# A change to a kernel

A Trainium2 kernel in raw Bass. Each change is traced through the code before it is run; then its result is given, and at the end why.

## The inputs

From the reference program:

~~~python
D_MODEL = 1024
BATCH = 1
SEQ = 256
DEPTH = 2
CHUNK = 64
N_META = 16
N_MIXERS = 2
EPS = 1e-6
GLA_HEADS = 4
GLA_KEY = D_MODEL // 2
GLA_DK = GLA_KEY // GLA_HEADS
GLA_DV = D_MODEL // GLA_HEADS
GLA_GATE_RANK = 16
GLA_TAU = 16.0
GLA_IN = 2 * GLA_KEY + 2 * D_MODEL
ATT_HEADS = 8
ATT_HEAD_DIM = D_MODEL // ATT_HEADS
KV_LATENT = 256
IDX_HEADS = 8
IDX_DIM = 64
TOPK_MAX = 256
Q_BLOCK = 128
DSA_IN = ATT_HEADS * ATT_HEAD_DIM + KV_LATENT + IDX_HEADS * IDX_DIM + IDX_DIM + IDX_HEADS
REL_BUCKETS = 32
REL_MAX_DIST = 128
D_FF = -(-(8 * D_MODEL) // (3 * 256)) * 256
N_GLA = (DEPTH + 1) // 2
N_DSA = DEPTH // 2
PAD = Q_BLOCK - N_META
N_A_LAYERS = DEPTH // 2
N_B_LAYERS = DEPTH - N_A_LAYERS
RMS_EPS = 1e-6
GN_EPS = 1e-5
ROPE_THETA = 10000.0
MASK_VALUE = -1e30
RET_HEADS = 4
RET_QK_DIM = D_MODEL // RET_HEADS
RET_V_DIM = 2 * D_MODEL // RET_HEADS
RET_IN = 2 * RET_HEADS * RET_QK_DIM + 2 * RET_HEADS * RET_V_DIM
MLA_HEADS = 8
MLA_NOPE = 128
MLA_ROPE = 64
def setup_inputs(seed=0):
    out = dict(first_inputs(seed))
    for name, value in second_inputs(seed + 1).items():
        if name != "x":
            out[name + "_2"] = value
    return out
def setup_inputs(seed=0):
    import zlib
    import numpy as np
    out = dict(_drawn_inputs(seed))
    spreads = {}
    factors = {'dsa_g_kv': 3.716,
     'norm_mix_g_2': 4.569,
     'norm_ffn_g_2': 4.986,
     'ret_gn_g_2': 8.0,
     'mla_norm_kv_g_2': 8.0,
     'mla_kv_a_norm_g_2': 8.0,
     'mla_q_a_norm_g_2': 8.0,
     'final_g_2': 2.783}
    for name, (base, spread) in spreads.items():
        noise = np.random.default_rng([zlib.crc32(name.encode()), seed]).standard_normal(out[name].shape)
        drawn = base * np.exp(spread * noise) if base else spread * noise
        out[name] = __import__('jax').numpy.asarray(drawn.astype(out[name].dtype))
    for name, factor in factors.items():
        out[name] = (out[name] * factor).astype(out[name].dtype)
    return out
~~~

## The kernel

This version passes the check below. Parts that the changes do not touch are left out, as marked.

~~~python
from contextlib import ExitStack
import numpy as np
import concourse.bass as bass
from concourse import mybir
F32 = mybir.dt.float32
F32R = mybir.dt.float32r
ALU = mybir.AluOpType
ACT = mybir.ActivationFunctionType
AX = mybir.AxisListType.X
P = 128
T = 272
NM = 16
TQ = 256
D = 1024
KC = 8
# ... lines 16 to 20 left out
NRAW = 3
# ... lines 22 to 27 left out
PAIRED = (1, 3)
# ... lines 29 to 35 left out
C_ID, C_COSR, C_SINR, C_COSM, C_SINM, C_SCAN, C_END = 0, 128, 400, 672, 944, 1216, 1488
# ... lines 37 to 42 left out
    def wait_ge(self, sem, v):
        if v > self.top.get(sem.name, 0):
            self.top[sem.name] = v
            self.e.wait_ge(sem, v)
class Banks:
    def __init__(self, banks, s_full, sems):
        self.banks, self.s_full, self.sems = banks, s_full, sems
        self.at, self.by, self.value, self.filled = {}, [], [], {}
        self.count, self.next = dict.fromkeys(sems, 0), dict.fromkeys(sems, 0)
    def take(self, w, key, by, steps=1):
        n = len(self.by)
        if n >= 4:
            w.wait_ge(self.sems[self.by[n - 4]], self.value[n - 4])
        self.count[by] += steps
        self.at[key] = n
        self.by.append(by)
        self.value.append(self.count[by])
        return self.banks[n % 4]
    def bank(self, key):
        return self.banks[self.at[key] % 4]
    def full(self, key):
        return self.s_full, self.filled[key]
    def emptied(self, key):
        n = self.at[key]
        return self.sems[self.by[n]], self.value[n]
    def empties(self, key, by):
        n = self.at[key]
        self.next[by] += 1
        assert self.by[n] == by and self.value[n] == self.next[by], key
        return self.sems[by]
class Split:
    def __init__(self, pair, s_hi, s_lo, base=0):
        self.pair, self.hi, self.lo = pair, pair[:, 0], pair[:, 1]
        self.s_hi, self.s_lo, self.base = s_hi, s_lo, base
def build(nc, A, out):
    ctx = ExitStack()
    with ctx:
        def sb(name, shape, dt=F32):
            return ctx.enter_context(nc.sbuf_tensor(name, shape, dt))
        def sem(name):
            return ctx.enter_context(nc.semaphore(name))
# ... lines 84 to 90 left out
        cst = sb("cst", [P, C_END])
# ... lines 92 to 94 left out
        eps6, eps5, one, spare = (small[:, i:i + 1] for i in range(4))
# ... lines 96 to 98 left out
        ssq = [sb(f"ssq{i}", [P, T]) for i in range(3)]
        sqt = sb("sqt", [P, 2, T])
        tmps = sb("tmp", [P, 6, T])
        tmp = [tmps[:, i, :] for i in range(6)]
# ... lines 103 to 175 left out
        m_qr = ar(4, TQ)
# ... lines 177 to 242 left out
        def qrope_slab(W, h0):
            def part(r, j):
# ... lines 245 to 306 left out
        units, slab_end, raw_full, filled = [], [], [], [0] * NRAW
# ... lines 308 to 313 left out
        NU = len(units)
        def unit_n(u):
            kc = units[u][2]
            return 8 if kc == "pad" else 6 if kc == "heads" else kc
# ... lines 318 to 332 left out
        s_mm, s_ax = sem("s_mm"), sem("s_ax")
        s_dyl, s_myl, s_dout, s_mout = sem("s_dyl"), sem("s_myl"), sem("s_dout"), sem("s_mout")
        lin = Banks(psum[0:4], s_mm, {"D": sem("s_lin_dve"), "A": sem("s_lin_act"), "do": s_dout, "mo": s_mout})
        aux = Banks(psum[4:8], s_ax, {"D": sem("s_aux_dve"), "A": sem("s_aux_act"), "d": s_dyl, "m": s_myl})
        s_raw = [sem(f"s_raw{i}") for i in range(NRAW)]
        s_hi, s_lo, s_pad = sem("s_hi"), sem("s_lo"), sem("s_pad")
        s_const, s_id, s_tab, s_row0, s_row, s_meta, s_mz, s_tsq, s_tr, s_diag, s_a2 = (
            sem(n) for n in ("s_const", "s_id", "s_tab", "s_row0", "s_row", "s_meta", "s_mz", "s_tsq", "s_tr", "s_diag",
                             "s_a2"))
        s_x = [sem(f"s_x{i}") for i in range(2)]
        s_gx = sem("s_gx")
        s_xh, s_xl, s_sq, s_ssq = ([sem(f"{n}{i}") for i in range(9)] for n in ("s_xh", "s_xl", "s_sq", "s_ssq"))
        s_rbc = sem("s_rbc")
        s_silu, s_prod, s_fh, s_fl, s_gsum, s_half = (
            sem(n) for n in ("s_silu", "s_prod", "s_fh", "s_fl", "s_gsum", "s_half"))
        s_gz, s_gv0, s_gact, s_gdve, s_gkd, s_gsq, s_ginv, s_gO, s_gsilu, s_gmul, s_gyh, s_gyl = (
            sem(n) for n in ("s_gz", "s_gv0", "s_gact", "s_gdve", "s_gkd", "s_gsq", "s_ginv", "s_gO", "s_gsilu",
                             "s_gmul", "s_gyh", "s_gyl"))
        (s_dhot, s_dzero, s_bd, s_bias, s_dki, s_dcs, s_dinv, s_dc, s_dch, s_dcl, s_acc, s_best, s_mask,
         s_bm, s_dmax, s_dexp, s_drc, s_dp, s_dyh) = (
            sem(n) for n in ("s_dhot", "s_dzero", "s_bd", "s_bias", "s_dki", "s_dcs", "s_dinv", "s_dc", "s_dch", "s_dcl",
                             "s_acc", "s_best", "s_mask", "s_bm", "s_dmax", "s_dexp", "s_drc", "s_dp", "s_dyh"))
        (s_rstage, s_rzero, s_metah, s_metasq, s_metal, s_both, s_jr, s_rms, s_fin, s_rcs, s_rrope, s_rsum, s_rsub,
         s_rsq, s_rinv, s_rO, s_rsilu, s_rmul, s_ryh, s_ryl) = (
            sem(n) for n in ("s_rstage", "s_rzero", "s_metah", "s_metasq", "s_metal", "s_both", "s_jr", "s_rms", "s_fin", "s_rcs",
                             "s_rrope", "s_rsum", "s_rsub", "s_rsq", "s_rinv", "s_rO", "s_rsilu",
                             "s_rmul", "s_ryh", "s_ryl"))
        s_dk = [sem(f"s_dk{i}") for i in range(2)]
        (s_mzero, s_xkh, s_xkl, s_mcs, s_kr, s_km, s_ckss, s_ckinv, s_ckn, s_xch, s_xcl, s_cqss, s_cqinv, s_cqn, s_xqh,
# ... lines 362 to 368 stand in the diff
            return Split(aa, s_fh, s_fl, FC * i)
        y_gla = Split(aa, s_gyh, s_gyl)
        y_dsa = Split(aa, s_dyh, s_dyl)
        y_ret = Split(aa, s_ryh, s_ryl)
# ... lines 373 to 377 left out
        unit_end = []
        block = ctx.enter_context(nc.Block())
        @block.tensor
# ... lines 381 to 389 stand in the diff
                w.wait_ge(s_lo, u + 1)
                for j, k in enumerate(ks):
                    w.wait_ge(x.s_hi, x.base + k0 + j + 1)
                    w.wait_ge(x.s_lo, x.base + k0 + j + 1)
                    if pair:
                        e.matmul(ps.rearrange("p (a n) -> p a n", a=2), hi[:, k, :], x.pair[:, :, k0 + j, n0:n1],
                                 start=first and j == 0, stop=False)
                    else:
                        e.matmul(ps[:, 0:n1 - n0], hi[:, k, :], x.hi[:, k0 + j, n0:n1], start=first and j == 0, stop=False)
                        e.matmul(ps[:, 0:n1 - n0], hi[:, k, :], x.lo[:, k0 + j, n0:n1], start=False, stop=False)
                    i = e.matmul(ps[:, 0:n1 - n0], lo[:, k, :], x.hi[:, k0 + j, n0:n1], start=False,
                                 stop=last and j == len(ks) - 1)
                i.then_inc(s_mm, 1)
                n_mm += 1
                if part is None or ks[-1] == unit_n(u) - 1:
                    unit_end.append(n_mm)
            def chunk(key, by, x, n0, n1, k0=0, part=None, pair=False):
# ... lines 407 to 424 stand in the diff
                            lin.filled[key] = n_mm
                        k0 += n
            def rows(stage, x, ks):
                nonlocal n_mm
                u = len(unit_end)
                for j in range(KC):
                    if ks[0] == 0 and j % 2 == 0:
                        lin.take(w, (stage, "sum", j // 2), stage + "o", 2)
                    ps = lin.bank((stage, "sum", j // 2))[:, (j % 2) * TQ:(j % 2) * TQ + TQ]
                    for q, k in enumerate(ks):
# ... lines 435 to 450 left out
            def done(i, key):
# ... lines 452 to 454 left out
                aux.filled[key] = n_ax
            def total(key, by, s_sum, v, buf, n):
                ps = small(key, by)
                w.wait_ge(s_const, 4)
                w.wait_ge(s_sum, v)
                done(e.matmul(ps[:, 0:n], ones[:, :], buf[:, 0:n], start=True, stop=True), key)
            def to_tokens(key, src, s_src, v):
                ps = small(key, "A")
                w.wait_ge(s_src, v)
                for g in range(3):
                    i = e.transpose(ps[:, g * P:(g + 1) * P], src[:, WIN[g]:WIN[g] + P], ident)
# ... lines 466 to 477 stand in the diff
            w.wait_ge(s_id, 16)
            w.wait_ge(s_row0, 16)
            done(e.transpose(ps[:, 0:16], grow[0:16, :], ident[0:16, 0:16]), "gain0")
            for b, (s_in, v) in enumerate(((s_x[0], 16), (s_meta, 16), (s_x[1], 16))):
# ... lines 482 to 484 left out
                for k in range(KC):
                    ring = lin if k < 4 else aux
                    key = ("x", k)
                    ps = ring.take(w, key, "A" if k < 2 else "D") if b == 0 else ring.bank(key)
# ... lines 489 to 515 left out
            def read_state(c):
                w.wait_ge(*lin.emptied(("gq", c)))
                for v in range(2):
                    ps = small(("gO", c, v), "A")
                    for g in range(5):
                        n0, n1 = (0, NM) if g == 0 else (NM + 64 * (g - 1), NM + 64 * g)
# ... lines 522 to 541 left out
            chunk(("gk", 3), "D", x, 0, T)
            for c in range(4):
                chunk(("gq", c), "D", x, 0, T)
            for s in range(16):
                chunk(("gv", s) if s < 8 else ("gr", s - 8), "D", x, 0, T)
# ... lines 547 to 550 left out
                if s in (1, 2):
                    gla_k(2 * s - 2)
                    gla_k(2 * s - 1)
                if 4 <= s < 12 and s % 2 == 0:
# ... lines 555 to 561 stand in the diff
                    ps = small(("b", a), "A")
                    w.wait_ge(s_dhot, 32)
                    done(e.matmul(ps[0:8, 0:T], d_rb, d_hot[:, a, :], start=True, stop=True), ("b", a))
            ffn(0, 0, bias_rows)
            x = norm_x(2)
            def index_head(hd):
                c, m = hd // 2, hd % 2
                w.wait_ge(*lin.emptied(("di", c)))
                w.wait_ge(*lin.emptied("dki"))
# ... lines 571 to 593 left out
            def attended(stage, hd, vt, pt):
# ... lines 595 to 597 left out
                    w.wait_ge(*aux.emptied((stage + "P", hd, b)))
                w.wait_ge(*aux.emptied((stage + "v", hd)))
                for b in range(2):
                    for g in range(b + 2):
# ... lines 602 to 610 stand in the diff
            for b in range(2):
                i = e.transpose(ps[:, b * P:(b + 1) * P], d_wT[:, b * P:(b + 1) * P], ident)
            done(i, "dw8")
            for c in range(4):
                chunk(("di", c), "D", x, NM, T)
# ... lines 616 to 618 left out
                if c == 1:
                    total("dct", "A", s_dcs, 3, ssq[1], T)
            for hd in range(8):
                chunk(("dK", hd), "A", x_c, 0, T, 0, range(2 * (hd % 4), 2 * (hd % 4) + 2))
# ... lines 623 to 670 left out
            def ret_after(s):
                hd, r = s // 8 - 1, s % 8
                if 0 <= hd < 4:
# ... lines 674 to 681 left out
                    if r == 7:
                        total(("rm", hd), "A", s_rsum, 3 * hd + 3, ssq[1], T)
                hd -= 1
                if 0 <= hd < 4 and r == 3:
                    total(("rr", hd), "A", s_rsq, 7 * hd + 7, ssq[2], T)
            def both_totals():
                ps = small("both", "D")
                w.wait_ge(s_const, 4)
                w.wait_ge(s_both, 8)
                done(e.matmul(ps[:, 0:T], ones[:, :], ssq[1][:, :], start=True, stop=True), "both")
                total(("n", 4), "A", s_ssq[4], 13, ssq[0], TQ)
# ... lines 693 to 701 stand in the diff
                if r == 0 and hd > 0:
                    ret_v(4 * hd - 1)
                ret_after(s)
            for c in range(16):
                chunk(("rg", c), "D", x, 0, T)
# ... lines 707 to 709 left out
            wide("r", y_ret, 0, 2)
            ffn(2, 0, lambda t: None)
            x = norm_x(6)
            def mla_v(c):
                to_tokens(("mv", c), tmp[4 + c % 2], *lin.emptied(("mv", c)))
# ... lines 715 to 721 stand in the diff
                    n = NKEY[b]
                    blk = slice(b * P, (b + 1) * P)
# ... lines 724 to 731 stand in the diff
            for c in range(2, 6):
                chunk(("ma", c), "D", x, NM, T)
                if c == 3:
                    total("mct", "A", s_ckss, 7, ssq[1], T)
            for hd in range(8):
                chunk(("mK", hd), "A", x_ck, 0, T)
                if hd >= 1:
                    mla_v(hd - 1)
                chunk(("mv", hd), "A", x_ck, 0, T)
                if hd == 3:
                    total("mqt", "A", s_cqss, 11, ssq[2], TQ)
            for a in range(2):
                chunk(("mr", a, 0), "D", x_cq, NM, T)
# ... lines 745 to 760 left out
            def turn(k):
                for b in range(2):
                    n = 2 * (k // 4) + b
                    key = ("res", n)
                    if n not in outs:
                        outs[n] = small(key, "AD"[n // 2])
                    w.wait_ge(s_hg, k + 1)
                    i = e.transpose(outs[n][:, (k % 4) * P:(k % 4) * P + P], e_hg[:, k, b * P:(b + 1) * P], ident)
# ... lines 769 to 779 stand in the diff
                    for c in range(2):
                        key = (3, "o", 2 * j + c)
                        ps = lin.take(w, key, "D") if p == 0 else lin.bank(key)
                        product(ps, y, NM, T, 8 * p, p == 0, p == 2, None, j < 3)
                        lin.filled[key] = n_mm
# ... lines 785 to 788 left out
            ps = lin.take(w, "fac", "A")
            w.wait_ge(s_ssq[8], 13)
            for b in range(2):
                i = e.matmul(ps[:, b:b + 1], ssq[0][:, b * P:(b + 1) * P], ones[:, 0:1], start=True, stop=True)
            i.then_inc(s_mm, 1)
            n_mm += 1
            lin.filled["fac"] = n_mm
        @block.scalar
        def _(e):
            w = Seen(e)
            u = 0
            def hi():
# ... lines 801 to 805 left out
                if u >= NFIRST:
                    w.wait_ge(s_mm, unit_end[u - NFIRST])
# ... lines 808 to 818 left out
            def wide(stage, parts, i, n0, g):
                table(ACT.Sqrt)
                for j in range(4):
                    for p in range(parts):
                        for c in range(2):
                            hi()
                            if p == parts - 1:
                                k = 2 * j + c
                                x_hi(i, k, n0, g(k), lin.emptied((stage, "o", k)))
# ... lines 828 to 847 left out
            def ffn(f, n0, between):
                n = T - n0
                def silu(c):
                    if f in PAIRED:
                        w.wait_ge(s_gsum, FC * PAIRED.index(f) + c + 1)
# ... lines 853 to 856 left out
                    e.activation(tmp[(2 * c + 1) % 6][:, 0:n], tmp[2 * c % 6][:, 0:n], ACT.Silu).then_inc(s_silu, 1)
                def y_hi(c):
                    w.wait_ge(s_prod, FC * f + c + 1)
                    e.activation(ah[:, c, n0:T], tmp[2 * c % 6][:, 0:n], ACT.Copy).then_inc(s_fh, 1)
# ... lines 861 to 1154 left out
            w.wait_ge(*lin.full((2, "o", KC - 1)))
# ... lines 1156 to 1171 left out
            for hd in range(8):
# ... lines 1173 to 1188 left out
                if hd >= 2:
                    w.wait_ge(*aux.full(("mv", hd - 2)))
                e.activation(tmp[4 + hd % 2][:, :], lin.bank(key)[:, 0:T], ACT.Copy).then_inc(lin.empties(key, "A"), 1)
# ... lines 1192 to 1196 left out
            for t in range(13):
# ... lines 1198 to 1213 left out
                if t < 8:
# ... lines 1215 to 1218 left out
                    e.activation(m_q[t % 3], lin.bank(key)[:, 0:TQ], ACT.Copy).then_inc(lin.empties(key, "A"), 1)
# ... lines 1220 to 1234 left out
            for b in range(2):
                key = ("res", b)
                w.wait_ge(s_fac, 1)
# ... lines 1238 to 1241 left out
        def _(e):
# ... lines 1243 to 1245 left out
            def lo():
                nonlocal u
                if u == NU:
                    return
                w.wait_ge(s_hi, u + 1)
                if u >= NUNIT:
                    w.wait_ge(s_mm, unit_end[u - NUNIT])
                for a, cols in pieces(u):
                    i = e.tensor_tensor(unit_lo(u)[:, :, cols], a, unit_hi(u)[:, :, cols].bitcast(F32), ALU.subtract)
                i.then_inc(s_lo, 1)
                u += 1
            def x_lo(i, k, n0, g):
                w.wait_ge(s_xh[i], k + 1)
                e.scalar_tensor_tensor(xl[:, k, n0:T], h[:, k, n0:T], g, xh[:, k, n0:T].bitcast(F32), ALU.mult,
                                       ALU.subtract).then_inc(s_xl[i], 1)
            def scaled(key, dst, n0=0):
                w.wait_ge(*lin.full(key))
                e.tensor_tensor(dst, lin.bank(key)[:, 0:T - n0], rbc[:, n0:T], ALU.mult).then_inc(lin.empties(key, "D"), 1)
# ... lines 1264 to 1267 left out
            def add_h(stage, k, n0):
                key = (stage, "o", k)
                w.wait_ge(*lin.full(key))
                if stage in PAIRED:
                    ps, t, at = lin.bank(key), tmp[4 + k % 2][:, 0:TQ], 14 * PAIRED.index(stage) + 2 * k
                    if k < 6:
                        e.tensor_reduce(t, ps.rearrange("p (a n) -> p n a", a=2), AX, ALU.add).then_inc(s_half, 1)
# ... lines 1275 to 1277 left out
                    else:
                        e.tensor_tensor(t, ps[:, 0:TQ], rbc[:, NM:T], ALU.mult).then_inc(s_half, 1)
                        w.wait_ge(s_half, 14 * PAIRED.index(stage) + k + 7)
                    e.tensor_tensor(h[:, k, NM:T], h[:, k, NM:T], t, ALU.add).then_inc(lin.empties(key, "D"), 1)
                    return
                e.tensor_tensor(h[:, k, n0:T], h[:, k, n0:T], lin.bank(key)[:, 0:T - n0], ALU.add).then_inc(
                    lin.empties(key, "D"), 1)
            def square(stage, k, i, sq0):
                w.wait_ge(*lin.emptied((stage, "o", k)))
                w.wait_ge(s_ssq[i], 2 * k - 3)
                e.tensor_tensor(sqt[:, k % 2, 0:T - sq0], h[:, k, sq0:T], h[:, k, sq0:T], ALU.mult).then_inc(s_sq[i], 1)
            def rows_h(stage, s_done, i, g):
                lo()
                for j in range(KC // 2):
                    w.wait_ge(*lin.full((stage, "sum", j)))
# ... lines 1293 to 1305 stand in the diff
                    for p in range(parts):
                        for c in range(2):
                            lo()
                            k = 2 * j + c
                            if p == parts - 1 and k < KC - 1:
                                if k:
                                    x_lo(i, k - 1, x0, g(k - 1))
                                    if also:
                                        also(k - 1)
                                add_h(stage, k, n0)
                                if k == 6:
# ... lines 1317 to 1329 stand in the diff
                    w.wait_ge(*lin.full(key))
                    e.tensor_reduce(t, lin.bank(key).rearrange("p (a n) -> p n a", a=2), AX, ALU.add).then_inc(
                        lin.empties(key, "D"), 1)
                    w.wait_ge(*lin.emptied(key))
                def gate(c):
                    t = tmp[2 * c % 6][:, 0:n]
                    if f in PAIRED:
# ... lines 1337 to 1340 left out
                def product(c):
                    t = tmp[2 * c % 6][:, 0:n]
                    w.wait_ge(s_silu, FC * f + c + 1)
                    if f in PAIRED:
                        sums((f, "u", c), t)
                    else:
                        scaled((f, "u", c), t, n0)
                        w.wait_ge(*lin.emptied((f, "u", c)))
                    e.tensor_tensor(t, t, tmp[(2 * c + 1) % 6][:, 0:n], ALU.mult).then_inc(s_prod, 1)
                def y_lo(c):
                    w.wait_ge(s_fh, FC * f + c + 1)
                    e.tensor_tensor(al[:, c, n0:T], tmp[2 * c % 6][:, 0:n], ah[:, c, n0:T].bitcast(F32),
                                    ALU.subtract).then_inc(s_fl, 1)
# ... lines 1354 to 1377 left out
            for k in range(KC):
                ring = lin if k < 4 else aux
                w.wait_ge(s_xh[0], k + 1)
                e.scalar_tensor_tensor(xl[:, k, :], ring.bank(("x", k))[:, P - NM:3 * P], G(gcol["norm_mix"] + k),
                                       xh[:, k, :].bitcast(F32), ALU.mult, ALU.subtract).then_inc(s_xl[0], 1)
# ... lines 1383 to 1396 left out
            def gate(c):
                key = ("z", c)
                w.wait_ge(*aux.full(key))
                e.tensor_scalar(g_za[:, c, :], aux.bank(key)[:, 0:T], G(gcol["gla_b_a"] + c), None, ALU.add).then_inc(
                    aux.empties(key, "D"), 1)
            def state(c):
                S = g_S[c % 3]
                for g in range(5):
# ... lines 1405 to 1410 left out
                        e.tensor_copy(S[:, 0, :], ps[:, 0:256]).then_inc(aux.empties(key, "D"), 1)
                    else:
                        w.wait_ge(s_gact, 6)
                        w.wait_ge(*aux.emptied(("gS", c, g - 1)))
                        e.scalar_tensor_tensor(S[:, g, :], S[:, g - 1, :], g_et[:, c, g:g + 1], ps[:, 0:256], ALU.mult,
                                               ALU.add).then_inc(aux.empties(key, "D"), 1)
# ... lines 1417 to 1439 left out
            e.tensor_tensor(gx[:, 0:KC], gains[:, f0:f0 + KC], gains[:, m0:m0 + KC], ALU.mult).then_inc(s_gx, 1)
            e.tensor_tensor(gx[:, KC:2 * KC], gains[:, f0:f0 + KC], gains[:, f0:f0 + KC], ALU.mult).then_inc(s_gx, 1)
# ... lines 1442 to 1452 left out
            for c in range(4):
                lo()
                if c == 1:
                    w.wait_ge(s_gact, 3)
                    e.scalar_tensor_tensor(g_za, g_za, 0.0, g_zb, ALU.min, ALU.subtract).then_inc(s_gdve, 1)
                    w.wait_ge(s_gdve, 1)
                    w.wait_ge(s_tab, 16)
                    for q in range(4):
                        e.tensor_tensor_scan(g_zb[:, q, :], cst[:, C_SCAN:C_SCAN + T], g_za[:, q, :], 0.0, ALU.mult,
                                             ALU.add).then_inc(s_gdve, 1)
                if c == 2:
                    w.wait_ge(s_gdve, 5)
                    e.tensor_tensor(g_za[:, :, 0:NM], g_zb[:, :, 0:NM], g_zb[:, :, NM - 1:NM].broadcast_to([P, 4, NM]),
                                    ALU.subtract).then_inc(s_gdve, 1)
# ... lines 1467 to 1531 left out
            def y_lo(stage, hd, s_y):
# ... lines 1533 to 1535 left out
                e.tensor_tensor(al[:, hd, NM:T], aux.bank(key)[:, 0:TQ], ah[:, hd, NM:T].bitcast(F32),
                                ALU.subtract).then_inc(aux.empties(key, stage), 1)
# ... lines 1538 to 1540 left out
            w.wait_ge(*lin.full("dki"))
# ... lines 1542 to 1545 left out
            e.tensor_tensor(d_kim[64:128, 1, :], ps[0:64, 0:T], rbc[0:64, :], ALU.mult).then_inc(lin.empties("dki", "D"), 1)
# ... lines 1547 to 1549 left out
            for c in range(4):
# ... lines 1551 to 1565 left out
                if c == 3:
                    for k in range(2):
                        w.wait_ge(s_dch, k + 1)
                        e.tensor_tensor(al[:, 8 + k, :], d_cf[:, k, :], ah[:, 8 + k, :].bitcast(F32),
                                        ALU.subtract).then_inc(s_dcl, 1)
# ... lines 1571 to 1586 left out
            for t in range(14):
# ... lines 1588 to 1604 left out
                if 0 <= hd < 8:
# ... lines 1606 to 1611 left out
                    e.tensor_tensor(E, aux.bank(key)[:, 0:NE], d_bias[:, hd, :], ALU.add).then_inc(aux.empties(key, "D"), 1)
# ... lines 1613 to 1627 left out
            def meta_square(t):
                if t >= 10 and t % 2 == 0 and t < 26:
                    k = (t - 10) // 2
                    m, total = h[:, k, 0:NM], ssq[1][:, 0:NM]
                    w.wait_ge(*aux.emptied(("meta", k)))
                    if k == 0:
                        e.tensor_tensor(total, m, m, ALU.mult).then_inc(s_metasq, 1)
                    else:
                        e.tensor_tensor(r_sqm, m, m, ALU.mult).then_inc(s_metasq, 1)
                        w.wait_ge(s_metasq, 2 * k)
                        e.tensor_tensor(total, total, r_sqm, ALU.add).then_inc(s_metasq, 1)
            ffn(1, NM, meta_square)
            for k in range(KC):
                w.wait_ge(s_metah, k + 1)
                e.scalar_tensor_tensor(xl[:, k, 0:NM], h[:, k, 0:NM], G(gcol["norm_mix_g_2"] + k),
                                       xh[:, k, 0:NM].bitcast(F32), ALU.mult, ALU.subtract).then_inc(s_metal, 1)
            def both(k):
                total, g = ssq[1][:, NM:T], gx[:, KC + k:KC + k + 1]
                if k == 0:
                    w.wait_ge(s_ssq[4], 1)
                    e.tensor_scalar(total, ssq[0][:, 0:TQ], g, None, ALU.mult).then_inc(s_both, 1)
                else:
                    w.wait_ge(s_both, k)
                    if k < 6:
                        w.wait_ge(s_ssq[4], 2 * k)
                    else:
# ... lines 1654 to 1667 stand in the diff
                w.wait_ge(s_rcs, 2)
                rope(T, ("rkq", hd, 2 * a), ("rkq", hd, 2 * a + 1), 0, T, r_cs, r_sn)
            def ret_after(s):
                hd, r = s // 8 - 1, s % 8
                if 0 <= hd < 4:
                    if r < 3:
                        key = ("rS", hd, r)
                        cols = slice(DOFF[r], DOFF[r] + NI[r])
# ... lines 1676 to 1681 left out
                    if r == 7:
                        w.wait_ge(*aux.emptied(("rm", hd)))
                        for v in range(4):
                            o = r_kq[:, OC[4 * hd + v], :]
                            e.tensor_tensor(o, o, tmp[0][:, :], ALU.subtract).then_inc(s_rsub, 1)
# ... lines 1687 to 1701 left out
            for s in range(32):
# ... lines 1703 to 1705 left out
                if s == 1:
                    w.wait_ge(*aux.full(("n", 4)))
                    e.tensor_scalar(rq, aux.bank(("n", 4))[:, 0:TQ], EPS, D * EPS * EPS, ALU.mult, ALU.add).then_inc(s_jr, 1)
                    w.wait_ge(*aux.full("both"))
                    ps = aux.bank("both")
                    e.tensor_scalar(rbc[:, 0:NM], ps[:, 0:NM], D * EPS, None, ALU.add).then_inc(s_jr, 1)
                    w.wait_ge(s_jr, 1)
                    e.tensor_tensor(rq, rq, ps[:, NM:T], ALU.add).then_inc(aux.empties("both", "D"), 1)
                if s == 2:
# ... lines 1715 to 1717 left out
                    e.tensor_tensor(r_cs, cst[:, C_COSR:C_COSR + T], rbc[:, :], ALU.mult).then_inc(s_rcs, 1)
                    e.tensor_tensor(r_sn, cst[:, C_SINR:C_SINR + T], rbc[:, :], ALU.mult).then_inc(s_rcs, 1)
# ... lines 1720 to 1754 left out
            for k in range(KC):
                w.wait_ge(s_xkh, k + 1)
                e.scalar_tensor_tensor(al[:, k, :], h[:, k, :], G(gcol["mla_norm_kv_g_2"] + k), ah[:, k, :].bitcast(F32),
                                       ALU.mult, ALU.subtract).then_inc(s_xkl, 1)
# ... lines 1759 to 1762 left out
            e.tensor_tensor(m_cs, cst[:, C_COSM:C_COSM + T], rbc[:, :], ALU.mult).then_inc(s_mcs, 1)
            e.tensor_tensor(m_sn, cst[:, C_SINM:C_SINM + T], rbc[:, :], ALU.mult).then_inc(s_mcs, 1)
# ... lines 1765 to 1775 left out
            e.tensor_tensor(tmp[3][low, :], ps[high, 0:T], m_cs[high, :], ALU.mult).then_inc(lin.empties("mkr", "D"), 1)
            w.wait_ge(*lin.emptied("mkr"))
            w.wait_ge(s_mzero, 1)
            for m in range(2):
                for n, op in ((0, ALU.subtract), (2, ALU.add)):
                    rows_ = slice(64 * m + 16 * n, 64 * m + 16 * n + 32)
                    e.tensor_tensor(m_km[rows_, m, :], tmp[n][low, :], tmp[n + 1][low, :], op).then_inc(s_km, 1)
            for c in range(2, 6):
# ... lines 1784 to 1791 left out
                if c == 5:
                    for k in range(4):
                        w.wait_ge(s_xch, k + 1)
                        e.tensor_tensor(al[:, 8 + k, :], m_ck[:, k, :], ah[:, 8 + k, :].bitcast(F32),
                                        ALU.subtract).then_inc(s_xcl, 1)
                scaled(("ma", c), m_cq[:, c, :], NM)
            for hd in range(8):
                lo()
                if hd == 4:
                    w.wait_ge(*aux.emptied("mqt"))
                    e.reciprocal(rst[1][:, 0:TQ], rst[1][:, 0:TQ]).then_inc(s_cqinv, 1)
                    w.wait_ge(s_cqinv, 1)
                    for k in range(6):
                        e.scalar_tensor_tensor(m_cq[:, k, :], m_cq[:, k, :], G(gcol["mla_q_a_norm_g_2"] + k),
                                               rst[1][:, 0:TQ], ALU.mult, ALU.mult).then_inc(s_cqn, 1)
                if hd == 5:
                    for k in range(6):
                        w.wait_ge(s_xqh, k + 1)
                        e.tensor_tensor(al[:, 12 + k, NM:T], m_cq[:, k, :], ah[:, 12 + k, NM:T].bitcast(F32),
                                        ALU.subtract).then_inc(s_xql, 1)
                lo()
            for a in range(2):
# ... lines 1814 to 1828 stand in the diff
                if 0 <= hd < 8:
                    w.wait_ge(*aux.emptied(("mL", hd)))
                    e.reciprocal(m_stat[:, 3, 2 * hd:2 * hd + 2], m_stat[:, 2, 2 * hd:2 * hd + 2]).then_inc(s_mrc, 1)
                if 0 <= t - 4 < 8:
# ... lines 1833 to 1859 left out
            e.reciprocal(e_fac, e_fac).then_inc(s_fac, 1)
            w.wait_ge(s_fac, 1)
# ... lines 1862 to 1866 left out
        def _(e):
            w = Seen(e)
            def pad(u):
                if u >= NFIRST:
                    w.wait_ge(s_mm, unit_end[u - NUNIT])
                e.memset(uh[u % NFIRST][:, :].bitcast(F32), 0.0).then_inc(s_pad, 1)
                e.memset(ul[u % NUNIT][:, :].bitcast(F32), 0.0).then_inc(s_pad, 1)
            def squares(i, stage, n0, between=None):
                total = ssq[0][:, 0:T - n0]
                w.wait_ge(*aux.full(("n", i - 1)))
                for k in range(KC):
# ... lines 1878 to 1880 left out
                    if k < 6:
# ... lines 1882 to 1887 left out
                        e.tensor_tensor(sq if k else total, src, src, ALU.mult).then_inc(s_ssq[i], 1)
                        w.wait_ge(s_ssq[i], 2 * k)
                    else:
                        w.wait_ge(s_sq[i], k - 5)
                        w.wait_ge(s_ssq[i], k + 5)
                    if i == 4 and k == 1:
                        w.wait_ge(s_both, 1)
                    if k:
                        e.tensor_tensor(total, total, sq, ALU.add).then_inc(s_ssq[i], 1)
# ... lines 1897 to 1900 left out
            def gla_y_lo(k):
                w.wait_ge(s_gyh, k + 1)
                e.tensor_tensor(al[:, k, :], g_O[:, k, :], ah[:, k, :].bitcast(F32), ALU.subtract).then_inc(s_gyl, 1)
            for c in range(4):
                total, sq = ssq[1 + c % 2][:, :], sqt[:, c % 2, :]
                if c >= 2:
                    w.wait_ge(*aux.full(("gt", c - 2)))
                for v in range(2):
                    o = g_O[:, 2 * c + v, :]
                    w.wait_ge(*aux.emptied(("gO", c, v)))
                    e.tensor_tensor(sq if v else total, o, o, ALU.mult).then_inc(s_gsq, 1)
                w.wait_ge(s_gsq, 3 * c + 2)
                e.tensor_tensor(total, total, sq, ALU.add).then_inc(s_gsq, 1)
# ... lines 1914 to 1920 left out
            total = ssq[1][:, :]
            w.wait_ge(*lin.emptied(("dc", 0)))
            e.tensor_tensor(total, d_cf[:, 0, :], d_cf[:, 0, :], ALU.mult).then_inc(s_dcs, 1)
            w.wait_ge(*lin.emptied(("dc", 1)))
            e.tensor_tensor(sqt[:, 0, :], d_cf[:, 1, :], d_cf[:, 1, :], ALU.mult).then_inc(s_dcs, 1)
            w.wait_ge(s_dcs, 2)
            e.tensor_tensor(total, total, sqt[:, 0, :], ALU.add).then_inc(s_dcs, 1)
            w.wait_ge(s_bias, 16 * 2 * (P // NR))
            w.wait_ge(s_mask, 1)
            def hide(hd):
                e.tensor_tensor(d_bias[:, hd, :], d_bias[:, hd, :], d_acc, ALU.add).then_inc(s_bm, 1)
# ... lines 1932 to 1944 left out
            def ret_rope(hd, a):
                c = 4 * a + hd
                w.wait_ge(*lin.emptied(("rkq", hd, 2 * a)))
                e.tensor_tensor(r_kq[:, 2 * c, :], tmp[0][:, :], tmp[1][:, :], ALU.subtract).then_inc(s_rrope, 1)
                w.wait_ge(*lin.emptied(("rkq", hd, 2 * a + 1)))
                e.tensor_tensor(r_kq[:, 2 * c + 1, :], tmp[2][:, :], tmp[3][:, :], ALU.add).then_inc(s_rrope, 1)
            def ret_sum(hd):
                o = [r_kq[:, OC[4 * hd + v], :] for v in range(4)]
                total = ssq[1][:, :]
                w.wait_ge(*aux.full(("rm", hd - 1) if hd else "both"))
                w.wait_ge(*aux.emptied(("rO", 4 * hd + 1)))
                e.tensor_tensor(total, o[0], o[1], ALU.add).then_inc(s_rsum, 1)
                for v in (2, 3):
                    w.wait_ge(*aux.emptied(("rO", 4 * hd + v)))
                    w.wait_ge(s_rsum, 3 * hd + v - 1)
                    e.tensor_tensor(total, total, o[v], ALU.add).then_inc(s_rsum, 1)
            def ret_squares(hd):
                total = ssq[2][:, :]
                if hd:
                    w.wait_ge(*aux.full(("rr", hd - 1)))
                for v in range(4):
                    o, sq = r_kq[:, OC[4 * hd + v], :], sqt[:, v % 2, :]
                    w.wait_ge(s_rsub, 4 * hd + v + 1)
                    e.tensor_tensor(sq if v else total, o, o, ALU.mult).then_inc(s_rsq, 1)
                    if v:
                        w.wait_ge(s_rsq, 7 * hd + 2 * v)
                        e.tensor_tensor(total, total, sq, ALU.add).then_inc(s_rsq, 1)
            def ret_y_lo(c):
                w.wait_ge(s_ryh, c + 1)
                e.tensor_tensor(al[:, c, :], r_kq[:, OC[c], :], ah[:, c, :].bitcast(F32), ALU.subtract).then_inc(s_ryl, 1)
# ... lines 1975 to 1993 left out
            def low_rank_squares(total, src, key, first, s_sum, n):
                for k, c in enumerate(first):
                    sq = sqt[:, k % 2, 0:n]
                    w.wait_ge(*lin.emptied((key, c)))
                    e.tensor_tensor(sq if k else total, src[:, c, :], src[:, c, :], ALU.mult).then_inc(s_sum, 1)
                    if k:
                        w.wait_ge(s_sum, 2 * k)
                        e.tensor_tensor(total, total, sq, ALU.add).then_inc(s_sum, 1)
# ... lines 2002 to 2007 stand in the diff
                for b in range(2):
                    Eb = E[:, KEYS[b]]
                    e.tensor_scalar(Eb, Eb, m_stat[:, 3, 2 * hd + b:2 * hd + b + 1], None, ALU.mult).then_inc(s_mp, 1)
# ... lines 2011 to 2013 left out
        def _(e):
# ... lines 2015 to 2020 left out
            e.dma_start(cst[:, 0:P], A["c_tab"][:, 0:P]).then_inc(s_id, 16)
            for b in range(2):
                e.dma_start(g_stage[:, 1 + b, :], A["x"][0, b * P:(b + 1) * P, :]).then_inc(s_x[b], 16)
            for s, (loads, made) in enumerate(slabs):
                if s == NRAW:
                    for r0, n, src in rows[1:]:
                        e.dma_start(grow[r0:r0 + n, :], src).then_inc(s_row, 16)
                    e.dma_start(cst[:, P:C_END], A["c_tab"][:, P:C_END]).then_inc(s_tab, 16)
# ... lines 2029 to 2035 left out
            for b in range(2):
                for half in range(2):
                    n = 2 * half + b
                    w.wait_ge(*aux.emptied(("res", n)))
                    e.dma_start(out[0, b * P:(b + 1) * P, half * 512:(half + 1) * 512], e_res[:, n, :]).then_inc(s_out, 16)
            e.wait_ge(s_out, 64)
def tables():
# ... lines 2043 to 2066 left out
    chunk = np.where(np.arange(T) < NM, 0, 1 + (np.arange(T) - NM) // 64)
    size = (NM, P, P)
    for hd in range(4):
# ... lines 2070 to 2086 left out
    arrays, A = {}, {}
# ... lines 2088 to 2091 left out
        A[name] = nc.dram_tensor("in_" + name, a.shape, F32, kind="ExternalInput").ap()
# ... lines 2093 to 2096 left out
~~~

## The check

Each version is built for the chip and then run in the instruction-level simulator with its race detector on. The run must end, and the outputs must be finite and agree with the reference within bounds. A version can fail by a data race, a semaphore race, a deadlock, NaN or inf, wrong values, a read of memory that it has not written, or a refusal by the build. The simulator fills memory that was never written with NaN and refuses most reads of bytes that still belong to an earlier tile.

## Change 1, to the kernel above

~~~diff
--- before.py
+++ after.py
@@ -362,7 +362,7 @@
          s_xql, s_qr, s_mmax, s_mrc, s_mp, s_myh) = (
             sem(n) for n in ("s_mzero", "s_xkh", "s_xkl", "s_mcs", "s_kr", "s_km", "s_ckss", "s_ckinv", "s_ckn", "s_xch",
                              "s_xcl", "s_cqss", "s_cqinv", "s_cqn", "s_xqh", "s_xql", "s_qr", "s_mmax", "s_mrc", "s_mp", "s_myh"))
-        s_hg, s_fac, s_out = (sem(n) for n in ("s_hg", "s_fac", "s_out"))
+        s_hg, s_fac, s_out, s_qs = (sem(n) for n in ("s_hg", "s_fac", "s_out", "s_qs"))
         def norm_x(i):
             return Split(xx, s_xh[i], s_xl[i])
         def ffn_y(i):
@@ -381,9 +381,9 @@
         def _(e):
             w = Seen(e)
             n_mm = n_ax = 0
-            def product(ps, x, n0, n1, k0=0, first=True, last=True, part=None, pair=False):
+            def product(ps, x, n0, n1, k0=0, first=True, last=True, part=None, pair=False, ahead=0):
                 nonlocal n_mm
-                u = len(unit_end)
+                u = len(unit_end) + ahead
                 hi, lo = unit_hi(u), unit_lo(u)
                 ks = range(unit_n(u)) if part is None else part
                 w.wait_ge(s_hi, u + 1)
@@ -407,18 +407,25 @@
                 ps = lin.take(w, key, by)
                 product(ps, x, n0, n1, k0, True, True, part, pair)
                 lin.filled[key] = n_mm
-            def halves(key, by, x, n0, n1, between):
-                ps = lin.take(w, key, by)
-                product(ps, x, n0, n1, 0, True, False, range(4))
-                between()
-                product(ps, x, n0, n1, 4, False, True, range(4, KC))
-                lin.filled[key] = n_mm
-            def wide(stage, x, n0, parts):
+            def together(keys, x, n0, n1, between=None, pair=False):
+                banks = [lin.take(w, key, "D") for key in keys]
+                for a, ps in enumerate(banks):
+                    product(ps, x, n0, n1, 0, True, False, range(6), pair, a)
+                if between:
+                    between()
+                for key, ps in zip(keys, banks):
+                    product(ps, x, n0, n1, 6, False, True, range(6, KC), pair)
+                    lin.filled[key] = n_mm
+            def wide(stage, x, n0, parts, side=0):
+                if side:
+                    together([(stage, "o", k) for k in range(side)], x, n0, T)
                 for j in range(4):
                     k0 = 0
                     for p in range(parts):
-                        n = unit_n(len(unit_end))
+                        n = unit_n(min(len(unit_end), NU - 1))
                         for c in range(2):
+                            if 2 * j + c < side:
+                                continue
                             key = (stage, "o", 2 * j + c)
                             ps = lin.take(w, key, "D") if p == 0 else lin.bank(key)
                             product(ps, x, n0, T, k0, p == 0, p == parts - 1, None, stage in PAIRED and j < 3)
@@ -466,12 +473,13 @@
                 done(i, key)
             def ffn(f, n0, between):
                 x = norm_x(2 * f + 1)
+                together([(f, "g", 0), (f, "g", 1)], x, n0, T, lambda: total(
+                    ("n", 2 * f + 1), "A", s_ssq[2 * f + 1], 13, ssq[0], T - n0), f in PAIRED)
                 for j in range(FC // 2):
                     for c in range(4):
                         key = (f, "gu"[c // 2], 2 * j + c % 2)
-                        chunk(key, "D", x, n0, T, 0, None, f in PAIRED)
-                        if j == 0 and c == 1:
-                            total(("n", 2 * f + 1), "A", s_ssq[2 * f + 1], 13, ssq[0], T - n0)
+                        if j or c >= 2:
+                            chunk(key, "D", x, n0, T, 0, None, f in PAIRED)
                         between(4 * j + c)
                 wide(f, ffn_y(f), n0, 3)
             ps = small("gain0", "D")
@@ -555,7 +563,7 @@
                     read_state((s - 4) // 2)
                 if 3 <= s < 11 and s % 2 == 1:
                     state((s - 3) // 2)
-            wide("g", y_gla, 0, 1)
+            wide("g", y_gla, 0, 1, 3)
             def bias_rows(t):
                 if t in (8, 9):
                     a = t - 8
@@ -602,9 +610,7 @@
                         i = e.matmul(ps[:, b * P:(b + 1) * P], vt[:, g, hd * P:(hd + 1) * P], pt[:, 2 * b + g, :],
                                      start=(g == 0), stop=(g == b + 1))
                 done(i, key)
-            chunk("dki", "D", x, 0, T)
-            total(("n", 2), "A", s_ssq[2], 13, ssq[0], T)
-            chunk(("dc", 0), "D", x, 0, T)
+            together(["dki", ("dc", 0)], x, 0, T, lambda: total(("n", 2), "A", s_ssq[2], 13, ssq[0], T))
             chunk(("dc", 1), "D", x, 0, T)
             ps = small("dw8", "D")
             w.wait_ge(s_dki, 1)
@@ -693,9 +699,9 @@
             for s in range(32):
                 hd, r = s // 8, s % 8
                 key = ("rkq", hd, r) if r < 4 else ("rv", 4 * hd + r - 4)
-                if s == 1:
-                    halves(key, "D", x, 0, T, both_totals)
-                else:
+                if s == 0:
+                    together([key, ("rkq", 0, 1)], x, 0, T, both_totals)
+                elif s > 1:
                     chunk(key, "D", x, 0, T)
                 if r >= 5:
                     ret_v(4 * hd + r - 5)
@@ -715,7 +721,8 @@
             def mla_logits(hd):
                 w.wait_ge(*lin.emptied(("mn", hd)))
                 w.wait_ge(*lin.emptied(("mK", hd)))
-                w.wait_ge(s_qr, 2 * (hd // 4) + 2)
+                w.wait_ge(s_qr, hd // 4 + 1)
+                w.wait_ge(s_qs, 4 * (hd // 4) + 4)
                 w.wait_ge(s_km, 4)
                 ps = small(("mL", hd), "A")
                 for b in range(2):
@@ -724,8 +731,7 @@
                     e.matmul(ps[:, KEYS[b]], m_q[hd % 3][:, blk], m_KT[:, hd, 0:n], start=True, stop=False)
                     i = e.matmul(ps[:, KEYS[b]], m_qr[:, hd // 2, blk], m_km[:, hd % 2, 0:n], start=False, stop=True)
                 done(i, ("mL", hd))
-            chunk(("ma", 0), "D", x, NM, T)
-            halves(("ma", 1), "D", x, NM, T, lambda: total(("n", 6), "A", s_ssq[6], 13, ssq[0], T))
+            together([("ma", 0), ("ma", 1)], x, NM, T, lambda: total(("n", 6), "A", s_ssq[6], 13, ssq[0], T))
             for c in range(4):
                 chunk(("mc", c), "D", x_k, 0, T)
             chunk("mkr", "D", x_k, 0, T)
@@ -769,11 +775,11 @@
                     if k % 4 == 3:
                         done(i, key)
             x = norm_x(7)
+            together([(3, "g", 0), (3, "g", 1)], x, NM, T, lambda: total(("n", 7), "A", s_ssq[7], 13, ssq[0], TQ), True)
             for j in range(FC // 2):
                 for c in range(4):
-                    chunk((3, "gu"[c // 2], 2 * j + c % 2), "D", x, NM, T, 0, None, True)
-                    if j == 0 and c == 1:
-                        total(("n", 7), "A", s_ssq[7], 13, ssq[0], TQ)
+                    if j or c >= 2:
+                        chunk((3, "gu"[c // 2], 2 * j + c % 2), "D", x, NM, T, 0, None, True)
             y = ffn_y(3)
             for j in range(4):
                 for p in range(3):
@@ -1293,13 +1299,14 @@
                     for k in (2 * j, 2 * j + 1):
                         half = lin.bank((stage, "sum", j))[:, (k % 2) * TQ:(k % 2) * TQ + TQ]
                         e.tensor_tensor(h[:, k, NM:T], h[:, k, NM:T], half, ALU.add).then_inc(s_done, 1)
+                    if j == 3:
+                        lo()
                     for k in (2 * j, 2 * j + 1):
+                        if k >= 6:
+                            w.wait_ge(s_done, k + 1)
+                            w.wait_ge(s_ssq[i], 2 * k - 3)
+                            e.tensor_tensor(sqt[:, k % 2, 0:TQ], h[:, k, NM:T], h[:, k, NM:T], ALU.mult).then_inc(s_sq[i], 1)
                         x_lo(i, k, NM, g(k))
-                lo()
-                for k in (6, 7):
-                    w.wait_ge(s_done, k + 1)
-                    w.wait_ge(s_ssq[i], 2 * k - 3)
-                    e.tensor_tensor(sqt[:, k % 2, 0:TQ], h[:, k, NM:T], h[:, k, NM:T], ALU.mult).then_inc(s_sq[i], 1)
                 lo()
             def wide(stage, parts, i, n0, x0, sq0, g, also=None):
                 for j in range(4):
@@ -1317,13 +1324,12 @@
                                     square(stage, k, i, sq0)
                             elif p == parts - 1:
                                 add_h(stage, k, n0)
+                                square(stage, k, i, sq0)
+                                if also:
+                                    also(k - 1)
+                                    also(k)
                                 x_lo(i, k - 1, x0, g(k - 1))
                                 x_lo(i, k, x0, g(k))
-                                if also:
-                                    also(k - 1)
-                                square(stage, k, i, sq0)
-                                if also:
-                                    also(k)
             def ffn(f, n0, between):
                 n = T - n0
                 def sums(key, t):
@@ -1654,14 +1660,14 @@
                         w.wait_ge(s_sq[4], k - 5)
                     e.scalar_tensor_tensor(total, sqt[:, k % 2, 0:TQ], g, total, ALU.mult, ALU.add).then_inc(s_both, 1)
             wide(1, 3, 4, NM, NM, NM, lambda k: gx[:, k:k + 1], both)
-            def rope(n, k1, k2, a, b, c1, s1):
+            def rope(n, k1, k2, a, b, c1, s1, last=2):
                 p1, p2 = lin.bank(k1)[:, 0:n], lin.bank(k2)[:, 0:n]
                 w.wait_ge(*lin.full(k1))
                 w.wait_ge(*lin.full(k2))
                 e.tensor_tensor(tmp[0][:, 0:n], p1, c1, ALU.mult)
                 e.tensor_tensor(tmp[1][:, 0:n], p2, s1, ALU.mult)
-                e.tensor_tensor(tmp[2][:, 0:n], p1, s1, ALU.mult).then_inc(lin.empties(k1, "D"), 1)
-                e.tensor_tensor(tmp[3][:, 0:n], p2, c1, ALU.mult).then_inc(lin.empties(k2, "D"), 1)
+                e.tensor_tensor(tmp[last][:, 0:n], p1, s1, ALU.mult).then_inc(lin.empties(k1, "D"), 1)
+                e.tensor_tensor(tmp[last + 1][:, 0:n], p2, c1, ALU.mult).then_inc(lin.empties(k2, "D"), 1)
             def ret_rope(hd, a):
                 w.wait_ge(s_rrope, 4 * hd + 2 * a)
                 w.wait_ge(s_rsub, 4 * (hd - 1))
@@ -1814,15 +1820,16 @@
                 lo()
                 lo()
                 if a == 1:
-                    w.wait_ge(s_qr, 2)
-                rope(TQ, ("mr", a, 0), ("mr", a, 1), NM, T, cst[:, C_COSM + NM:C_COSM + T], cst[:, C_SINM + NM:C_SINM + T])
-                for m, op in ((0, ALU.subtract), (2, ALU.add)):
-                    w.wait_ge(*lin.emptied(("mr", a, m // 2)))
-                    for g in range(4):
-                        rows_ = slice(32 * g, 32 * g + 32)
-                        to = slice(64 * (g % 2) + 16 * m, 64 * (g % 2) + 16 * m + 32)
-                        i = e.tensor_tensor(m_qr[to, 2 * a + g // 2, :], tmp[m][rows_, 0:TQ], tmp[m + 1][rows_, 0:TQ], op)
-                    i.then_inc(s_qr, 1)
+                    w.wait_ge(s_qr, 1)
+                    w.wait_ge(*aux.full(("mv", 7)))
+                rope(TQ, ("mr", a, 0), ("mr", a, 1), NM, T, cst[:, C_COSM + NM:C_COSM + T], cst[:, C_SINM + NM:C_SINM + T],
+                     2 + 2 * a)
+                w.wait_ge(*lin.emptied(("mr", a, 0)))
+                for g in range(4):
+                    rows_ = slice(32 * g, 32 * g + 32)
+                    to = slice(64 * (g % 2), 64 * (g % 2) + 32)
+                    i = e.tensor_tensor(m_qr[to, 2 * a + g // 2, :], tmp[0][rows_, 0:TQ], tmp[1][rows_, 0:TQ], ALU.subtract)
+                i.then_inc(s_qr, 1)
             for t in range(13):
                 lo()
                 hd = t - 3
@@ -2002,6 +2009,15 @@
             low_rank_squares(ssq[1][:, :], m_ck, "mc", range(4), s_ckss, T)
             w.wait_ge(s_ckss, 7)
             low_rank_squares(ssq[2][:, 0:TQ], m_cq, "ma", range(6), s_cqss, TQ)
+            for a in range(2):
+                w.wait_ge(*lin.emptied(("mr", a, 1)))
+                for g in range(4):
+                    rows_ = slice(32 * g, 32 * g + 32)
+                    to = slice(64 * (g % 2) + 32, 64 * (g % 2) + 64)
+                    w.wait_ge(s_qs, 4 * a + g)
+                    e.tensor_tensor(m_qr[to, 2 * a + g // 2, :], tmp[2 + 2 * a][rows_, 0:TQ], tmp[3 + 2 * a][rows_, 0:TQ],
+                                    ALU.add).then_inc(s_qs, 1)
+            w.wait_ge(s_qs, 8)
             for hd in range(8):
                 E = m_E[hd % 4]
                 w.wait_ge(s_mrc, hd + 1)
~~~

### Trace

1. Hunks in order.
   - A semaphore `s_qs` is added.
   - `product` gains `ahead`, which offsets the unit index `u`.
   - `halves` is replaced by `together`, and PE `wide` gains `side`.
   - PE `ffn` opens with a pair of `together` units.
   - `wide("g", ...)` gets `side=3`.
   - `dki`/`dc 0`, `rkq 0,0`/`rkq 0,1`, `ma 0`/`ma 1` and the last layer's `g 0`/`g 1` go through `together`.
   - `mla_logits` waits on `s_qr` with new values and on `s_qs`.
   - DVE `rows_h` moves a `lo()` and the squares of k = 6, 7.
   - DVE `wide` moves `square` and `also` before `x_lo` at k = 7.
   - `rope` gains `last`. The MLA rope keeps only the subtracts on DVE and writes tmp[4], tmp[5] for a = 1.
   - Pool gets the eight adds into `m_qr`.

2. Unit arithmetic in `together`, two keys, U = len(unit_end). Pass one gives u = U and U+1 with `range(6)`. `ks[-1] == unit_n(u) - 1` is 5 == 7, so nothing is appended. Pass two has ahead 0 and `range(6, 8)`, so 7 == 7 and it appends; the next key then sees U+1. With three keys the indices are U, U+1, U+2 in both passes. Operand k is `hi[:, k]` against `x.hi[:, k0 + j]`: k0 = 0 gives 0..5, k0 = 6 gives 6, 7. This matches for units of 8 blocks.

3. Are the accumulation groups intact? `start=first and j == 0` fires once per key and each key has its own bank from `lin.take`. The Trainium skill's PSUM page says first_mm clears only the output's bank in the quadrants written, so interleaved groups in three banks do not clear each other. With `pair`, the first matmul starts all 512 columns and the lo matmul adds on 0:256; pass two has `first` False. The arguments parse properly: the lambda body ends with `total(...)`, and `f in PAIRED` is the next argument.

4. Ring order. `together` takes keys in the same sequence as the removed chunks: g0 then g1, dki then dc0, ma0 then ma1, o0..o2. So `value` and the assert in `empties` still agree. `lin.filled[key] = n_mm` is set after pass two, and `unit_end` likewise, so consumers wait for the complete product. At most three banks are held out of four, so the third take waits on the entry four back, never on a key of the group itself.

5. Can the early use of U+1 or U+2 deadlock? PE needs `s_lo` of U+2 before it fills `("g","o",0)`. DVE `wide` runs `lo()` and then `add_h(0)`, which waits for that fill. This needs DVE to be two units ahead on entry and at least three slots; ACT is alike with `hi()` and `x_hi`. The values of NUNIT and NFIRST and the opening `lo()` calls are left out, so nothing is concluded against it. In the printed part, `lo()` waits only on `s_hi` and on `unit_end[u - NUNIT]`, and a lead of two with three slots satisfies it: `lo` for U+2 waits for unit U-1 at latest.

6. `wide` on PE with side 3, parts 1: j = 0 skips both, j = 1 skips k = 2 and takes k = 3, j = 2, 3 take 4..7. Eight units in all, as DVE's eight `lo()` calls expect. `min(len(unit_end), NU - 1)` only guards the index.

7. `total` moves before the last two blocks. It waits `s_ssq` 13: Pool gives 1 + 2·5 = 11 through k = 5, then 12 and 13 after DVE's `s_sq` 1 and 2. DVE issues those squares without needing PE's pass two: `square` waits `lin.emptied((stage, "o", 7))`, from its own `add_h`. No cycle. For `rkq`, `both_totals` also needs `s_both` 8 from `also(7)`, now even earlier in DVE order. DVE's reads of `"both"` and `("n", 4)` stay at s = 1.

8. Does moving `square(7)` before `also(6)` race on `sqt[:, 1]`? `both(5)` on DVE reads sqt[:, 1], and earlier `also(6)` waited `s_both` 6, which proved that read finished. Now `square(7)` comes first. It waits the increment of `add_h(7)`, issued after `both(5)` on the same engine. The Trainium skill's VectorE page describes a sequence in which the next op, unless it is not held, starts after the pipe drains, but warns that the drain does not make a read after a write safe. This is a write after a read, with a completion wait on a later op of that FIFO between. `rope` rests on the same fact, since tmp[0] and tmp[1] carry no increment and are read by Pool after `emptied(k1)`. Pool's read of slot 1 for k = 5 is closed by `s_ssq` 11. `both(6)` reads slot 0, which `square(7)` leaves alone.

9. `rows_h`: at j = 3 the adds of k = 6, 7 come first, then `lo()`, then square 6, `x_lo(6)`, square 7, `x_lo(7)`. `w.wait_ge(s_done, k + 1)` is 7 and 8, both issued. `s_ssq` 9 and 11 come from Pool on k ≤ 5. Could the `lo()` before `x_lo(6)` need PE work that needs x_lo? It is the last but one `lo()` of the section; at a lead of NUNIT it would wait on the section's last but one unit, already consumed when `("sum", 3)` is full. A larger lead is not possible within the slots.

10. MLA rope. a = 0 writes tmp[0..3]; DVE subtracts into `m_qr[to, 0:2]` and `s_qr` becomes 1. a = 1 waits `s_qr` 1 before rewriting tmp[0], tmp[1], then writes tmp[4], tmp[5], so Pool's tmp[2], tmp[3] survive. Who used tmp[4], tmp[5]? ACT copies `("mv", hd)` there and PE transposes them. The wait on `aux.full(("mv", 7))` covers head 7, and head 6 by the order of `s_ax`. The issue point of `mla_v(7)` is left out; the wait can only cycle if it follows the third `mn` take, which the printed lines do not show.

11. Pool adds. The wait on `lin.emptied(("mr", a, 1))` is the increment on the `tmp[last + 1]` write; the tmp[2+2a] write is earlier on DVE. Targets: g = 0: rows 32..64; g = 1: 96..128, with block `2 * a + g // 2`. The old code with m = 2 gave 64·(g%2)+32: identical, and disjoint from the subtract rows 0..32 and 64..96. Each add waits `s_qs` 4a+g, values 0..7, each reachable.

12. Legality: operands are SBUF, both inputs share a start quadrant, and the output starts in another for some g (in 0..32, out 32..64). The Trainium skill says each Pool core works on its native 16 partitions for `tensor_tensor` and states no refusal of shifted outputs. It remains an open risk. DVE already made such shifts.

13. Readers: `mla_logits(hd)` with hd 0..3 needs blocks 0, 1: `s_qr` 1 and `s_qs` 4. hd 4..7 needs blocks 2, 3: 2 and 8. Correct. Later writers of tmp[2..5] are the last FFN, behind logits that waited `s_qs` 8. Pool's closing wait of 8 is met.

14. Weighing: no fault is certain on the printed lines. The riskiest new access is DVE's write of tmp[4], tmp[5] against PE's transposes, closed by `w.wait_ge(*aux.full(("mv", 7)))`. Residual doubt lies in the unseen unit lead under `side=3` (a hang) and in the shifted Pool outputs. The forecast is a pass.

Verdict before the run: it passes the check (chance of passing: 77 in 100).

### Result

The version passed the check. It also gave the right result on a Trainium2 chip.

## Why change 1 passed

A near version failed with a data race:

~~~text
RaceCondition: Serialization hazard (Pool instruction with Q7 core 0 reading SBUF partitions 32-47 then Pool instruction with Q7 core 2 reading SBUF partitions 32-47): the earlier instruction is Pool instruction #238 and engine Pool is only synchronized with Pool instructions through #236 when the current instruction issues; two Q7 cores both reading, or both writing, the same 16 SBUF partitions at the same time can corrupt data and hang the Pool engine (seen on trn2 hardware). Make the Pool engine wait for the earlier instruction's completion before it issues the current one.
Earlier instruction:
[cut]
~~~

From that version to this one (the hunks that bear on the fault; 2 others are left out):

~~~diff
--- before.py
+++ after.py
@@ -723,5 +723,5 @@
                 w.wait_ge(*lin.emptied(("mK", hd)))
                 w.wait_ge(s_qr, hd // 4 + 1)
-                w.wait_ge(s_qs, hd // 4 + 1)
+                w.wait_ge(s_qs, 4 * (hd // 4) + 4)
                 w.wait_ge(s_km, 4)
                 ps = small(("mL", hd), "A")
@@ -1822,6 +1822,7 @@
                 if a == 1:
                     w.wait_ge(s_qr, 1)
-                    w.wait_ge(s_qs, 1)
-                rope(TQ, ("mr", a, 0), ("mr", a, 1), NM, T, cst[:, C_COSM + NM:C_COSM + T], cst[:, C_SINM + NM:C_SINM + T])
+                    w.wait_ge(*aux.full(("mv", 7)))
+                rope(TQ, ("mr", a, 0), ("mr", a, 1), NM, T, cst[:, C_COSM + NM:C_COSM + T], cst[:, C_SINM + NM:C_SINM + T],
+                     2 + 2 * a)
                 w.wait_ge(*lin.emptied(("mr", a, 0)))
                 for g in range(4):
@@ -2014,6 +2015,8 @@
                     rows_ = slice(32 * g, 32 * g + 32)
                     to = slice(64 * (g % 2) + 32, 64 * (g % 2) + 64)
-                    i = e.tensor_tensor(m_qr[to, 2 * a + g // 2, :], tmp[2][rows_, 0:TQ], tmp[3][rows_, 0:TQ], ALU.add)
-                i.then_inc(s_qs, 1)
+                    w.wait_ge(s_qs, 4 * a + g)
+                    e.tensor_tensor(m_qr[to, 2 * a + g // 2, :], tmp[2 + 2 * a][rows_, 0:TQ], tmp[3 + 2 * a][rows_, 0:TQ],
+                                    ALU.add).then_inc(s_qs, 1)
+            w.wait_ge(s_qs, 8)
             for hd in range(8):
                 E = m_E[hd % 4]
~~~

The easiest place to break is the handover on Pool from the 32-partition adds to the full-height work on `m_E`. As the message counts them, Q7 cores are numbered from an operand's start partition. The add with g = 1 reads `tmp` at `slice(32, 64)`, so core 0 reads partitions 32-47. An instruction starting at partition 0 and taller than 32 partitions reads them with core 2. The message states the hazard: both at once can corrupt data and hang Pool.

In the near version only the last add of each group incremented `s_qs`, and DVE's `w.wait_ge(s_qs, 1)` ordered group a = 1 after group a = 0. That fits "synchronized ... through #236": #236 is likely the last add of a = 0 and #238 the g = 1 add of a = 1. The later instruction is likely the first `e.tensor_scalar(Eb, Eb, ...)`; the message cuts off its names. `s_mrc` did not order it, because heads 0 to 3 then needed only `s_qs` 1.

Now every add increments `s_qs`, each waits `4 * a + g`, and `w.wait_ge(s_qs, 8)` stands before the `m_E` loop, so all eight are complete. `mla_logits` follows the new count with 4 and 8. The a = 1 products that Pool adds go to tmp[4] and tmp[5], after `aux.full(("mv", 7))`.

The trace in hindsight. The pass was reached without the real hazard. Step 12 is false for these adds: it has each core on its "native 16 partitions", but cores count from the operand's start, so for rows 32 to 63 core 0 takes 32-47. Step 13 recounted `s_qs` rightly and said "Pool's closing wait of 8 is met", yet missed that this wait is what keeps two cores off the same partitions. Step 11 likewise treated the waits 0 to 7 only as reachable. Steps 5, 9 and 10 rested partly on left-out unit counts and the place of `mla_v(7)`; the result settles that neither the unit lead nor the wait on `("mv", 7)` hangs. It also settles the shifted Pool outputs, on simulator and chip.

To carry over. When partition-sliced Pool instructions are added before full-height ones, count Q7 cores from each operand's start partition, and check that a wait or an explicit drain on Pool covers the completion of every sliced instruction that reads partitions another core will read, or writes partitions another core will write.
